# A change to a kernel

A Trainium2 kernel in Tile. Each change is traced through the code before it is run; then its result is given, and at the end why.

## The inputs

From the reference program:

~~~python
D_MODEL = 1024
BATCH = 1
SEQ = 512
DEPTH = 2
CHUNK = 64
Q_BLOCK = 128
ATT_HEADS = 8
ATT_HEAD_DIM = 64
IDX_HEADS = 8
IDX_DIM = 64
TOPK_MAX = 256
ROPE_THETA = 500000.0
ROPE_FRACTION_DIV = 4
GLA_HEADS = 4
GLA_DK = 128
GLA_DV = 256
GLA_GATE_RANK = 16
GLA_TAU = 16.0
D_FF = 2816
CONV_WIDTH = 3
LN_EPS = 1e-5
DN_ALPHA = (2.0 * DEPTH) ** 0.25
DN_BETA = (8.0 * DEPTH) ** -0.25
ATT_WIDTH = ATT_HEADS * ATT_HEAD_DIM
IDXQ_WIDTH = IDX_HEADS * IDX_DIM
GLA_K_WIDTH = GLA_HEADS * GLA_DK
GLA_V_WIDTH = GLA_HEADS * GLA_DV
IN_SPLITS = (ATT_WIDTH, ATT_WIDTH, ATT_WIDTH,
             IDXQ_WIDTH, IDX_DIM, IDX_HEADS,
             GLA_K_WIDTH, GLA_K_WIDTH, GLA_V_WIDTH, GLA_GATE_RANK, GLA_V_WIDTH,
             D_MODEL, D_MODEL)
IN_WIDTH = sum(IN_SPLITS)
kernel_name = "hybrid_dsa_gla_convffn_deepnorm"
F32 = jnp.float32
_drawn_inputs = setup_inputs
def setup_inputs(seed: int = 0) -> dict:
    key = jax.random.key(seed)
    ks = jax.random.split(key, 20)
    L, D = DEPTH, D_MODEL
    nrm = lambda k, shape, s: jax.random.normal(k, shape, F32) * s
    x = jax.random.normal(ks[0], (BATCH, SEQ, D), F32)
    offs = jax.random.randint(ks[1], (BATCH, 1), 0, 64) * CHUNK
    positions = (offs + jnp.arange(SEQ, dtype=jnp.int32)[None, :]).astype(jnp.int32)
    return {
        "x": x,
        "positions": positions,
        "w_in": nrm(ks[2], (L, D, IN_WIDTH), D ** -0.5),
        "gla_w_gate": nrm(ks[3], (L, GLA_GATE_RANK, GLA_K_WIDTH), GLA_GATE_RANK ** -0.5),
        "gla_b_gate": nrm(ks[4], (L, GLA_K_WIDTH), 0.1) + 1.0,
        "gla_norm_g": 1.0 + nrm(ks[5], (L, GLA_V_WIDTH), 0.02),
        "p_attn": nrm(ks[6], (L, ATT_WIDTH, D), ATT_WIDTH ** -0.5),
        "p_gla": nrm(ks[7], (L, GLA_V_WIDTH, D), GLA_V_WIDTH ** -0.5),
        "w_mix_out": nrm(ks[8], (L, D, D), DN_BETA * D ** -0.5),
        "b_mix_out": nrm(ks[9], (L, D), 0.02),
        "ln1_g": 1.0 + nrm(ks[10], (L, D), 0.02),
        "ln1_b": nrm(ks[11], (L, D), 0.02),
        "w_up": nrm(ks[12], (L, D, 2 * D_FF), D ** -0.5),
        "conv_w": nrm(ks[13], (L, CONV_WIDTH, 2 * D_FF), CONV_WIDTH ** -0.5),
        "conv_b": nrm(ks[14], (L, 2 * D_FF), 0.02),
        "w_down": nrm(ks[15], (L, D_FF, D), DN_BETA * D_FF ** -0.5),
        "ln2_g": 1.0 + nrm(ks[16], (L, D), 0.02),
        "ln2_b": nrm(ks[17], (L, D), 0.02),
    }
def setup_inputs(seed=0):
    import zlib
    import numpy as np
    out = dict(_drawn_inputs(seed))
    spreads = {}
    factors = {'gla_w_gate': 3.309, 'gla_b_gate': 6.229, 'gla_norm_g': 8.0, 'conv_b': 5.879}
    for name, (base, spread) in spreads.items():
        noise = np.random.default_rng([zlib.crc32(name.encode()), seed]).standard_normal(out[name].shape)
        drawn = base * np.exp(spread * noise) if base else spread * noise
        out[name] = __import__('jax').numpy.asarray(drawn.astype(out[name].dtype))
    for name, factor in factors.items():
        out[name] = (out[name] * factor).astype(out[name].dtype)
    return out
~~~

## The kernel

This version passes the check below. Parts that the changes do not touch are left out, as marked.

~~~python
import math
from contextlib import ExitStack
import numpy as np
import concourse.bass as bass
import concourse.bacc as bacc
import concourse.tile as tile
from concourse import mybir
from concourse.masks import make_identity
F32 = mybir.dt.float32
F32R = mybir.dt.float32r
I32 = mybir.dt.int32
AF = mybir.ActivationFunctionType
ALU = mybir.AluOpType
PSUM = bass.MemoryType.PSUM
DRAM = bass.MemoryType.DRAM
D, S, L = 1024, 512, 2
KT = D // 128
TB = S // 128
HEADS, HD = 8, 64
GH, DK, DV = 4, 128, 256
RANK = 16
FF = 2816
NF = FF // 128
TOPK = 128
EPS = 1e-5
ALPHA = (2.0 * L) ** 0.25
IK0 = 32
NSM = IK0 + 64 + 8
THETA = 500000.0
NEG = -1e30
OUT_OF_REACH = -1e38
TAKEN = -3e38
ROPED = ("iq", "aq", "ak")
TM_CHUNKS = ["iq", "gk", "gv0", "gv1", "aq", "ak", "av"]
COL = {"aq": 0, "ak": 512, "av": 1024, "iq": 1536, "ik": 2048, "iw": 2112, "gq": 2120, "gk": 2632,
       "gv0": 3144, "gv1": 3656, "glr": 4168, "gr": 4184, "ga": 5208, "gb": 6232}
FM = {"gq": 0, "gr": 4, "ga": 12, "gb": 20, "pgla": 28, "up": 36}
NFM = 36 + 2 * NF
KA = 14
def two_pi_parts():
    parts, rest = [], 2 * math.pi
    for _ in range(3):
        m, e = math.frexp(rest)
        c = math.floor(m * 4096) / 4096 * 2.0 ** e
        parts.append(c)
        rest -= c
    parts.append(float(np.float32(rest)))
    return parts
class Trunk:
    def __init__(self, ctx, tc, a, out):
        self.tc, self.nc, self.a, self.out = tc, tc.nc, a, out
        pool = lambda n, b, **k: ctx.enter_context(tc.tile_pool(name=n, bufs=b, **k))
# ... lines 53 to 68 left out
    def name(self, p):
        self.uid += 1
        return f"{p}{self.uid}"
    def u(self, dt=F32R, shape=(128, 2, 512)):
        return self.big.tile(list(shape), dt, name=self.name("u"), tag="u")
    def h(self, tag="h", bufs=None):
        return self.half.tile([128, 512], F32, name=self.name(tag), tag=tag, bufs=bufs)
    def small(self, shape, dt=F32, tag="s", bufs=None):
        return self.tiny.tile(list(shape), dt, name=self.name(tag), tag=tag, bufs=bufs)
    def mid(self):
        return self.lay.tile([128, 2, 256], F32R, name=self.name("mid"), tag="mid", bufs=3)
    def bank(self, pool):
        return pool.tile([128, 512], F32, name=self.name("ps"), tag="ps")
    def spawn(self, gen, rate=1):
        t = [gen, rate, False]
        self.tasks.append(t)
        return t
    def step(self, t):
        try:
            next(t[0])
        except StopIteration:
            t[2] = True
            self.tasks.remove(t)
    def tick(self):
        for t in list(self.tasks):
            for _ in range(t[1]):
                if not t[2]:
                    self.step(t)
    def finish(self, *ts):
        while any(not t[2] for t in ts):
            for t in ts:
                if not t[2]:
                    self.step(t)
    def plan(self, key, src, n=1024):
        self.seq.append((key, src, n))
    def pump(self, ahead, parts=None):
        while self.nsp < len(self.seq) and len(self.ready) < ahead:
            key, src, n = self.seq[self.nsp]
            self.nsp += 1
            raw = self.wraw.tile([128, n], F32, name=self.name("raw"), tag="raw")
            self.nc.sync.dma_start(raw.rearrange(src[1], **src[2]) if src[1] else raw, src[0])
            w = self.wsp.tile([128, 2, n], F32R, name=self.name("w"), tag="w")
            with self.tc.high_priority():
                for c in parts or (slice(0, n),):
                    self.split(w[:, 0, c], w[:, 1, c], raw[:, c])
            self.ready.append((key, w))
    def weight(self, key, keep=0):
        self.pump(4 + keep)
        k, w = self.ready.pop(0)
        assert k == key, (k, key)
        return w
    def split(self, hi, lo, src):
        first = self.nc.scalar.copy(hi, src)
        self.nc.vector.tensor_sub(lo, src, hi.bitcast(F32))
        return first
    def mm3(self, out, lh, ll, rh, rl, start, stop, high_first=False):
        mm = self.nc.tensor.matmul
        if high_first:
            mm(out, lh, rh, start=start, stop=False)
            mm(out, ll, rh, start=False, stop=False)
            mm(out, lh, rl, start=False, stop=stop)
            return
        mm(out, lh, rl, start=start, stop=False)
        mm(out, ll, rh, start=False, stop=False)
        mm(out, lh, rh, start=False, stop=stop)
    def fm_tile(self, w, tok=(0, S), ps=None):
        if ps is None:
            ps = self.bank(self.acc)
        t0, t1 = tok
        for k in range(KT):
            self.mm3(ps[:, t0:t1], w[:, 0, k * 128:(k + 1) * 128], w[:, 1, k * 128:(k + 1) * 128],
                     self.xT[:, k, 0, t0:t1], self.xT[:, k, 1, t0:t1], k == 0, k == KT - 1)
            if k % 2:
                self.tick()
        return ps
    def tm_chunk(self, l, chunk, evac, k_outer=False):
        ps = [self.bank(self.acc) for _ in range(TB)]
        for g in range(4):
            w = self.weight((l, chunk, g)).rearrange("p z (k n) -> p z k n", k=2)
            def mm(tb, kk):
                k, c = 2 * g + kk, slice(tb * 128, (tb + 1) * 128)
                self.mm3(ps[tb], self.xT[:, k, 0, c], self.xT[:, k, 1, c], w[:, 0, kk], w[:, 1, kk],
                         k == 0, k == KT - 1, k_outer and not g)
            if k_outer:
                for tb in range(TB):
                    mm(tb, 0)
            for tb in range(TB):
# ... lines 156 to 158 left out
                if g == 3:
                    with self.tc.high_priority():
                        evac(tb, ps[tb])
    def fm_chunk(self, l, chunk, evac, t0=0):
        ps = [self.bank(self.acc) for _ in range(4)]
        for g in range(4):
            w = self.weight((l, chunk, g)).rearrange("p z (k n) -> p z k n", k=2)
            for m in range(4):
                c = slice(m * 128, (m + 1) * 128)
                for kk in range(2):
                    k = 2 * g + kk
                    self.mm3(ps[m][:, t0:], w[:, 0, kk, c], w[:, 1, kk, c], self.xT[:, k, 0, t0:],
                             self.xT[:, k, 1, t0:], k == 0, k == KT - 1)
                self.tick()
                if g == 3:
                    with self.tc.high_priority():
                        evac(m, ps[m])
    def after(self, prev, fn, *a, **k):
        if prev is None:
            return fn(*a, **k)
        with self.tc.issue_after(getattr(prev, "ins", prev)):
            return fn(*a, **k)
    def constants(self):
        nc = self.nc
        c = self.cst
        self.ident = c.tile([128, 128], F32, name="ident")
        make_identity(nc, self.ident)
        trif = self.h()
        nc.gpsimd.memset(trif[:, :128], 1.0 / 16)
        nc.gpsimd.affine_select(trif[:, :128], trif[:, :128], pattern=[[-1, 128]], base=-1, channel_multiplier=1,
                                compare_op=ALU.is_ge, fill=0.0)
        nc.gpsimd.memset(trif[64:128, 0:64], 0.0)
        nc.gpsimd.memset(trif[:, 128:262], 0.0)
        nc.gpsimd.memset(trif[0:64, 134:135], 1.0 / 16)
        nc.gpsimd.memset(trif[64:128, 135:136], 1.0 / 16)
        self.tri = c.tile([128, 128], F32R, name="tri")
        nc.vector.tensor_copy(self.tri, trif[:, :128])
        self.ends = c.tile([128, 134], F32R, name="ends")
        nc.vector.tensor_copy(self.ends, trif[:, 128:262])
        self.nhalf = c.tile([128, 16], F32, name="nhalf")
        nc.gpsimd.memset(self.nhalf, -0.5)
        self.bias0 = c.tile([128, 128], F32, name="bias0")
        nc.gpsimd.memset(self.bias0, 0.0)
        nc.gpsimd.memset(self.bias0[0:64, 64:128], NEG)
    def rope_tables(self, prev):
        nc, c = self.nc, self.cst
        v = nc.vector
        pi_ = c.tile([128, TB], I32, name="posi")
        self.after(prev, nc.scalar.dma_start, pi_, self.a["positions"])
        pf = self.small([128, TB, 1], tag="pf", bufs=1)
        v.tensor_copy(pf[:, :, 0], pi_)
        inv = self.small([128, 8], tag="inv", bufs=1)
        for i in range(8):
            v.memset(inv[:, i:i + 1], float(np.float32(THETA ** (-i * 2.0 / 16))))
        sh = [128, TB, 8]
        ang, n, kh, kl, r = (self.h()[:, :TB * 8].rearrange("p (t i) -> p t i", t=TB) for _ in range(5))
        v.tensor_tensor(ang, pf.to_broadcast(sh), inv.unsqueeze(1).to_broadcast(sh), ALU.mult)
        magic = 1.5 * 2.0 ** 23
        v.tensor_scalar(n, ang, 1.0 / (2 * math.pi), magic, op0=ALU.mult, op1=ALU.add)
        v.tensor_scalar(n, n, magic, None, op0=ALU.subtract)
        v.tensor_scalar(kh, n, magic * 512, None, op0=ALU.add)
        v.tensor_scalar(kh, kh, magic * 512, None, op0=ALU.subtract)
        v.tensor_sub(kl, n, kh)
        src = ang
        for p in two_pi_parts():
            v.scalar_tensor_tensor(r, kh, -p, src, op0=ALU.mult, op1=ALU.add)
            v.scalar_tensor_tensor(r, kl, -p, r, op0=ALU.mult, op1=ALU.add)
            src = r
        lim = 3.14159250259
        v.tensor_scalar(r, r, lim, -lim, op0=ALU.min, op1=ALU.max)
        self.cos2 = c.tile([128, TB, 1, 16], F32, name="cos2")
        self.sin2 = c.tile([128, TB, 1, 16], F32, name="sin2")
        nc.scalar.activation(self.sin2[:, :, 0, 8:16], r, AF.Sin)
        nc.scalar.activation(kh, r, AF.Sin, scale=0.5)
        v.tensor_scalar(self.sin2[:, :, 0, 0:8], self.sin2[:, :, 0, 8:16], -1.0, None, op0=ALU.mult)
        v.tensor_mul(kl, kh, kh)
        for j in range(2):
            v.tensor_scalar(self.cos2[:, :, 0, j * 8:j * 8 + 8], kl, -2.0, 1.0, op0=ALU.mult, op1=ALU.add)
    def table_task(self):
        nc = self.nc
        self.ropeT = self.cst.tile([128, 2, S], F32, name="ropeT")
        sh = [128, TB, 8, 8]
        for _ in range(8):
            yield
        for z, parts in enumerate(((self.cos2, 0, 1), (self.sin2, 1, 0))):
            t = self.h()
            tv = t.rearrange("p (t r h) -> p t r h", t=TB, h=HEADS)
            for j in range(2):
                src = parts[0][:, :, 0, 8 * parts[1 + j]:8 * parts[1 + j] + 8]
                nc.vector.tensor_copy(tv[:, :, 8 * j:8 * j + 8], src.unsqueeze(3).to_broadcast(sh))
            yield
            ps = self.bank(self.tps)
            for tb in range(TB):
                nc.tensor.transpose(ps[:, tb * 128:(tb + 1) * 128], t[:, tb * 128:(tb + 1) * 128], self.ident)
            nc.scalar.copy(self.ropeT[:, z], ps)
            yield
    def rope(self, x, tb, heads):
        v = self.nc.vector
        sh = [128, heads, 16]
        cs, sn = self.cos2[:, tb].to_broadcast(sh), self.sin2[:, tb]
        p = self.small([128, heads, 16], tag="ra", bufs=1)
        q = self.small([128, heads, 16], tag="rb", bufs=1)
        v.tensor_mul(p, x[:, :, 0:16], cs)
        half = [128, heads, 8]
        v.tensor_mul(q[:, :, 0:8], x[:, :, 8:16], sn[:, :, 0:8].to_broadcast(half))
        v.tensor_mul(q[:, :, 8:16], x[:, :, 0:8], sn[:, :, 8:16].to_broadcast(half))
        v.tensor_add(x[:, :, 0:16], p, q)
    def layer_consts(self, l, prev=None):
        nc, a = self.nc, self.a
        raw = self.h()
        nc.gpsimd.memset(raw[:96], 0.0)
        for r in (0, 32, 64):
            prev = self.after(prev, nc.scalar.dma_start, raw[r:r + RANK + 1, :], a["w_gate"][l])
        self.wgate_raw = raw
        self.normg = self.lay.tile([128, 8], F32, name=self.name("ng"), tag="ng")
        prev = self.after(prev, nc.scalar.dma_start, self.normg, a["norm_g"][l])
        self.convw = self.lay.tile([128, 2 * NF, 3], F32, name=self.name("cw"), tag="cw")
        prev = self.after(prev, nc.scalar.dma_start, self.convw, a["conv_w"][l])
        self.convb = self.lay.tile([128, 2 * NF], F32, name=self.name("cb"), tag="cb")
        prev = self.after(prev, nc.scalar.dma_start, self.convb, a["conv_b"][l])
    def row(self, name, l):
        t = self.u(F32, (128, 1024))
        self.nc.scalar.dma_start(t, self.a[name][l:l + 1, :].to_broadcast([128, 1024]))
        return t
    def rstd_steps(self, var, n, wait=0):
        v = self.nc.vector
        ve, r, t = (self.small([128, 16], tag="rs")[:, :n] for _ in range(3))
        v.tensor_scalar(ve, var, EPS, None, op0=ALU.add)
        self.nc.gpsimd.tensor_tensor(r, ve, self.nhalf[:, :n], ALU.pow)
        for _ in range(wait):
            yield
        v.tensor_mul(t, r, r)
        v.tensor_mul(t, t, ve)
        v.tensor_scalar(t, t, -0.5, 1.5, op0=ALU.mult, op1=ALU.add)
        v.tensor_mul(r, r, t)
        return r
    def rstd(self, var, n):
        try:
            next(self.rstd_steps(var, n))
        except StopIteration as e:
            return e.value
    def plan_all(self, l):
        a = self.a
        P = self.plan
        fm = lambda m: P((l, "fm", m), (a["w_fm"][l, m], None))
        small = lambda: P((l, "small"), (a["w_small"][l], None), KT * NSM)
        for c in self.order[l]:
            if c == "small":
                small()
            elif c.startswith("gq"):
                fm(FM["gq"] + int(c[2:]))
            else:
                for g in range(4):
                    P((l, c, g), (a["w_tm"][l, TM_CHUNKS.index(c), g], None))
# ... lines 313 to 341 left out
    def do_small(self, l, pool):
        nc = self.nc
        w = self.weight((l, "small")).rearrange("p z (k m) -> p z k m", k=KT)
        ps = self.bank(pool)
        for k in range(KT):
            self.mm3(ps[:NSM], w[:, 0, k], w[:, 1, k], self.xT[:, k, 0], self.xT[:, k, 1], k == 0, k == KT - 1)
        self.sm = self.h()
        nc.scalar.copy(self.sm[:NSM], ps[:NSM])
        gl = self.gl
        nc.scalar.copy(gl[:RANK], ps[:RANK])
        nc.scalar.copy(gl[64:64 + RANK], ps[:RANK])
        nc.vector.tensor_sub(gl[32:32 + RANK], ps[:RANK], gl[:RANK].bitcast(F32))
        raw = self.wgate_raw
        self.wgate = self.h("r", 2).bitcast(F32R)
        nc.scalar.copy(self.wgate[:96], raw[:96])
        nc.vector.tensor_sub(self.wgate[64:96], raw[64:96], self.wgate[64:96].bitcast(F32))
    def decay_task(self):
        nc = self.nc
        self.dec = self.lay.tile([128, GH, 8], F32, name=self.name("dec"), tag="dec")
        ab, mn = [self.u(F32) for _ in range(2)], [self.u(F32) for _ in range(2)]
        last = None
        act = nc.scalar.activation
        for i in range(2):
            for j in range(2):
                tb = 2 * i + j
                z = self.bank(self.sps)
                nc.tensor.matmul(z, self.gl[:96, tb * 128:(tb + 1) * 128], self.wgate[:96],
                                 start=True, stop=True)
                act(ab[i][:, j], z, AF.Abs)
                nc.vector.tensor_scalar(mn[i][:, j], z, 0.0, None, op0=ALU.min)
                yield
            last = self.after(last, act, ab[i], ab[i], AF.Exp, scale=-1.0)
        tot = self.bank(self.tps)
        self.expE = [self.u(F32) for _ in range(2)]
        def parts(tb):
            lt = self.u()
            self.split(lt[:, 0], lt[:, 1], mn[tb // 2][:, tb % 2])
            return lt
        last = self.after(last, act, ab[0], ab[0], AF.Ln, bias=1.0)
        nc.vector.tensor_sub(mn[0][:, 0], mn[0][:, 0], ab[0][:, 0])
        ahead = parts(0)
        nc.vector.tensor_sub(mn[0][:, 1], mn[0][:, 1], ab[0][:, 1])
        last = self.after(last, act, ab[1], ab[1], AF.Ln, bias=1.0)
        nc.vector.tensor_sub(mn[1], mn[1], ab[1])
        for _ in range(9):
            yield
        for tb in range(TB):
            lt = ahead
            if tb < TB - 1:
                ahead = parts(tb + 1)
            e = self.bank(self.sps)
            for z in (1, 0):
                nc.tensor.matmul(e, self.tri, lt[:, z], start=z == 1, stop=z == 0)
            for z in (1, 0):
                nc.tensor.matmul(tot, self.ends[:, 6 - 2 * tb:134 - 2 * tb], lt[:, z], start=tb == 0 and z == 1,
                                 stop=tb == TB - 1 and z == 0)
            last = self.after(last, act, self.expE[tb // 2][:, tb % 2], e, AF.Exp)
            yield
            yield
        t = self.h()
        nc.scalar.copy(t[:32], tot[:32])
        ps = self.bank(self.tps)
        for h in range(GH):
            nc.tensor.transpose(ps[:, h * 32:(h + 1) * 32], t[:32, h * DK:(h + 1) * DK], self.ident[:32, :32])
        act(self.dec, ps[:, :GH * 32].rearrange("p (h c) -> p h c", h=GH)[:, :, :8], AF.Exp)
        yield
    def ik_task(self):
        nc = self.nc
        yield
        ps = self.bank(self.tps)
        for tb in range(TB):
            nc.tensor.transpose(ps[:, tb * 128:tb * 128 + NSM], self.sm[:NSM, tb * 128:(tb + 1) * 128],
                                self.ident[:NSM, :NSM])
        t = self.h()
        tv = t.rearrange("p (t f) -> p t f", t=TB)
        nc.scalar.copy(tv[:, :, 0:NSM - IK0], ps.rearrange("p (t f) -> p t f", t=TB)[:, :, IK0:NSM])
        self.iw = self.small([128, TB, HEADS], tag="iw", bufs=1)
        nc.vector.tensor_scalar(self.iw, tv[:, :, 64:64 + HEADS], HEADS ** -0.5, None, op0=ALU.mult)
        yield
        for tb in range(TB):
            self.rope(tv[:, tb, 0:64].unsqueeze(1), tb, 1)
        nc.vector.tensor_copy(tv[:, :, 64:128], tv[:, :, 0:64])
        yield
        ps = self.bank(self.tps)
        for tb in range(TB):
            nc.tensor.transpose(ps[:, tb * 128:(tb + 1) * 128], tv[:, tb], self.ident)
        self.ikT = self.u()
        self.split(self.ikT[:, 0], self.ikT[:, 1], ps)
        yield
    def staged(self, dr, late=False, cut=0):
        nc = self.nc
        v = nc.vector
        rows = dr.rearrange("(z m p) n -> m p z n", z=2, m=4)
        held = []
        def write(m, src):
            t = self.u()
            self.split(t[:, 0, cut:], t[:, 1, cut:], src[:, cut:])
            nc.gpsimd.dma_start(rows[m][:, :, cut:], t[:, :, cut:].bitcast(F32))
        def turn(src):
            self.finish(self.tables)
            x, y = self.h(), self.h()
            c = slice(cut, S)
            v.tensor_mul(x[:, c], src[:, c], self.ropeT[:, 0, c])
            v.tensor_mul(y[:64, c], src[64:, c], self.ropeT[64:, 1, c])
            v.tensor_mul(y[64:, c], src[:64, c], self.ropeT[:64, 1, c])
            v.tensor_add(x[:, c], x[:, c], y[:, c])
            return x
        def later(raw):
            x = turn(raw)
            yield
            write(0, x)
            yield
        def evac(m, ps):
            if m == 0 and late:
                raw = self.h()
                nc.scalar.copy(raw, ps)
                self.rotation = later(raw)
            elif m == 0:
                held.append(turn(ps))
            else:
                write(m, ps)
                if m == 1 and held:
                    write(0, held[0])
        return evac
    def load_task(self, dr, dst, low=None, cut=0):
        rows = dr.rearrange("(q h) n -> q h n", h=HEADS)
        load = self.nc.gpsimd.dma_start
        if low is not None:
            yield from self.rotation
        for _ in range(4):
            yield
        for hp in range(4):
            src = rows[:, 2 * hp:2 * hp + 2]
            t = self.u()
            if low is None:
                load(t[:, :, cut:].bitcast(F32), src[:, :, cut:])
            else:
                lo = self.u()
                for j in range(2):
                    load(t[64 * j:64 * j + 64].bitcast(F32), src[:64])
                    load(lo[64 * j:64 * j + 64].bitcast(F32), src[64:])
                low.append(lo)
            yield
            yield
            dst.append(t)
        for _ in range(2):
            yield
    def headwise(self, ps):
        t = self.u(F32R, (128, HEADS, 2, 64))
        self.split(t[:, :, 0], t[:, :, 1], ps.rearrange("p (h d) -> p h d", h=HEADS))
        return t.rearrange("p h z d -> p h (z d)")
    def mm2(self, out, q, k, kl):
        mm = self.nc.tensor.matmul
        mm(out, q, k, start=True, stop=False)
        mm(out, q, kl, start=False, stop=True)
    def index_task(self, iqT, deps):
        for d in deps:
            while not d[2]:
                yield
        nc = self.nc
        score = {}
        for qb in range(TB - 1, 0, -1):
            n = 128 * (qb + 1)
            sc = self.lay.tile([128, n], F32, name=self.name("sc"), tag=f"sc{qb}")
            score[qb] = sc
            q = slice(qb * 128, (qb + 1) * 128)
            for h in range(HEADS):
                ps = self.bank(self.sps)
                self.mm2(ps[:, :n], iqT[h // 2][:, h % 2, q], self.ikT[:, 0, :n], self.ikT[:, 1, :n])
                t = self.h("r", 2)
                nc.scalar.activation(t[:, :n], ps[:, :n], AF.Relu, scale=HD ** -0.5)
                w = self.iw[:, qb, h:h + 1]
                if h == 0:
                    nc.vector.tensor_scalar(sc, t[:, :n], w, None, op0=ALU.mult)
                else:
                    nc.vector.scalar_tensor_tensor(sc, t[:, :n], w, sc, op0=ALU.mult, op1=ALU.add)
                yield
            nc.vector.memset(sc[0:64, n - 64:n], OUT_OF_REACH)
        self.bias = {0: self.bias0}
        for qb in range(TB - 1, 0, -1):
            sc = score[qb]
            for r in range(TOPK // 8):
                m8 = self.small([128, 8], tag="m8")
                nc.vector.max(m8, sc)
                nc.vector.match_replace(sc, m8, sc, TAKEN)
                yield
            nc.vector.tensor_scalar(sc, sc, -2e38, NEG, op0=ALU.is_gt, op1=ALU.mult)
            self.bias[qb] = sc
            yield
    def scan_task(self, h0):
        while h0 and 0 not in self.read_done:
            yield
        nc = self.nc
        hs = (h0, h0 + 1)
        on = [self.u(F32, (128, 2, 2, DV)) for _ in range(2)]
        mv = self.small([128, TB, 2, 2], tag="mv")
        states = [self.h().rearrange("p (h v) -> p h v", h=2) for _ in range(2)]
        halves = (slice(0, 64), slice(64, 128))
        def update(tb):
            kd, gv = self.kd[tb], self.gv[h0 // 2][tb]
            kv = [self.bank(self.tps).rearrange("p (h v) -> p h v", h=2) for _ in halves]
            for i, h in enumerate(hs):
                kc, col = slice(h * DK, (h + 1) * DK), slice(i * DV, (i + 1) * DV)
                for n, (x, y) in enumerate(((0, 1), (1, 0), (0, 0))):
                    for p, o in zip(halves, kv):
                        nc.tensor.matmul(o[:, i], kd[p, x, kc], gv[p, y, col], start=n == 0, stop=n == 2)
            ss = []
            for j, o in enumerate(kv):
                c = 2 * tb + j
                with self.tc.high_priority():
                    t = self.u(F32R, (128, 2, 2, DV))
                    if c == 0:
                        self.split(t[:, 0], t[:, 1], o)
                        nc.vector.tensor_copy(states[1], o)
                    else:
                        old, state = states[c % 2], states[1 - c % 2]
                        for i, h in enumerate(hs):
                            nc.vector.scalar_tensor_tensor(state[:, i], old[:, i], self.dec[:, h, c:c + 1], o[:, i],
                                                           op0=ALU.mult, op1=ALU.add)
                        self.split(t[:, 0], t[:, 1], state)
                    ss.append(t)
            return ss
        def read(tb, j, ss):
            q, p = slice(tb * 128, (tb + 1) * 128), halves[j]
            o = self.bank(self.sps).rearrange("p (h v) -> p h v", h=2)
            for i, h in enumerate(hs):
                gq = self.gq[h]
                self.mm3(o[:, i], gq[:, 0, q], gq[:, 1, q], ss[:, 0, i], ss[:, 1, i], True, True)
            nc.scalar.copy(on[tb // 2][p, tb % 2], o[p])
            if j:
                for i in range(2):
                    bs = self.small([128, 6], tag="bs")
                    nc.vector.bn_stats(bs, on[tb // 2][:, tb % 2, i])
                    nc.vector.bn_aggr(mv[:, tb, i], bs)
        for tb in range(TB):
            ss = update(tb)
            for j in range(2):
                for _ in range(3 - j):
                    yield
                read(tb, j, ss[j])
            yield
        self.read_done.add(h0)
        yield
        r = yield from self.rstd_steps(mv[:, :, :, 1].rearrange("p t h -> p (t h)"), 2 * TB, 2)
        shift = self.small([128, 2 * TB], tag="sh", bufs=2)
        nc.vector.scalar_tensor_tensor(shift, mv[:, :, :, 0].rearrange("p t h -> p (t h)"), -1.0, r, op0=ALU.mult,
                                       op1=ALU.mult)
        yield
        for tb in range(TB):
            for i in range(2):
                x, j = on[tb // 2][:, tb % 2, i], 2 * tb + i
                nc.scalar.activation(x, x, AF.Identity, scale=r[:, j:j + 1], bias=shift[:, j:j + 1])
                yield
        for i, h in enumerate(hs):
            self.on[h] = [on[tb // 2][:, tb % 2, i] for tb in range(TB)]
    def softmax_steps(self, h, qT, kT, out):
        nc = self.nc
        hp = h // 2
        wide, slim = self.u(F32, (128, 1024)), self.h()
        at = {0: slim[:, 256:384], 1: slim[:, :256], 2: wide[:, 512:896], 3: wide[:, :512]}
        for qb in range(TB):
            n = 128 * (qb + 1)
            q = slice(qb * 128, (qb + 1) * 128)
            ps = self.bank(self.sps)
            k = kT[hp][:, h % 2, :n]
            nc.tensor.matmul(ps[:, :n], qT[hp][:, h % 2, q], k, start=True, stop=False)
            nc.tensor.matmul(ps[:, :n], self.ql[hp][:, h % 2, q], k, start=False, stop=True)
            lg = at[qb]
            mx = self.small([128, 4], tag="mx")
            nc.vector.tensor_tensor_reduce(out=lg, in0=ps[:, :n], in1=self.bias[qb], scale=1.0, scalar=TAKEN,
                                           op0=ALU.add, op1=ALU.max, accum_out=mx[:, 0:1])
            nc.vector.tensor_scalar(mx[:, 1:2], mx[:, 0:1], -(HD ** -0.5), None, op0=ALU.mult)
            nc.scalar.activation(lg, lg, AF.Exp, bias=mx[:, 1:2], scale=HD ** -0.5, accum_out=mx[:, 2:3])
            nc.vector.reciprocal(mx[:, 3:4], mx[:, 2:3])
            nc.vector.tensor_scalar(lg, lg, mx[:, 3:4], None, op0=ALU.mult)
            out.append(lg)
            yield
    def values_steps(self, h, P, V):
        nc = self.nc
        hp, p = h // 2, slice(64 * (h % 2), 64 * (h % 2) + 64)
        if h % 2 == 0:
            self.attnT[hp] = self.u()
        at = self.attnT[hp]
        PT = []
        for sb in range(TB):
            if sb == 0:
                pt = self.u()
            elif sb == 1:
                pt = self.lay.tile([128, 2, 384], F32R, name=self.name("pt"), tag="pt1")
            else:
                pt = self.mid()[:, :, :S - sb * 128]
            ps = self.bank(self.tps)
            for qb in range(sb, TB):
                nc.tensor.transpose(ps[:, qb * 128:(qb + 1) * 128], P[qb][:, sb * 128:(sb + 1) * 128], self.ident)
            self.split(pt[:, 0], pt[:, 1], ps[:, sb * 128:])
            PT.append(pt)
            yield
        ps = self.bank(self.sps)
        mm = nc.tensor.matmul
        for sb in range(TB):
            out, v, last = ps[:, sb * 128:], V[sb][:, h], sb == TB - 1
            if not sb:
                mm(out, v, PT[sb][:, 0], start=True, stop=False)
            mm(out[:64], v[:, :64], PT[sb][:, 1], start=False, stop=False)
            if sb:
                mm(out, v, PT[sb][:, 0], start=False, stop=last)
        low = self.h()
        nc.scalar.copy(low[:64], ps[64:])
        nc.vector.tensor_add(low[p], ps[:64], low[:64])
        self.split(at[p, 0], at[p, 1], low[p])
        yield
    def attention_task(self, qT, kT, V, deps):
        for d in deps:
            while not d[2]:
                yield
        prev = None
        for h in range(HEADS):
            while len(kT) <= h // 2:
                yield
            P = []
            yield from self.softmax_steps(h, qT, kT, P)
            if prev:
                yield from self.values_steps(h - 1, prev, V)
            prev = P
        yield from self.values_steps(HEADS - 1, prev, V)
    def gr_tile(self, l, k):
        if k % 2 == 0:
            self.gr.append(self.u(F32))
        self.nc.scalar.copy(self.gr[k // 2][:, k % 2], self.fm_tile(self.weight((l, "fm", FM["gr"] + k))))
    def gated_task(self):
        nc = self.nc
# ... lines 673 to 694 left out
        ya = self.bank(self.acc)
        w = self.wpa[:, :, m % 2]
        for k in range(4):
            self.mm3(ya, w[:, 0, k], w[:, 1, k], self.attnT[k][:, 0], self.attnT[k][:, 1], k == 0, k == 3)
        nc.vector.tensor_mul(sa, ya, sa)
        self.sa[m] = sa
    def merge_b(self, l, m):
        nc = self.nc
        yb = self.bank(self.acc)
        w = self.weight((l, "fm", FM["pgla"] + m))
        for k in range(KT):
            c = slice(k * 128, (k + 1) * 128)
            self.mm3(yb, w[:, 0, c], w[:, 1, c], self.oT[k][:, 0], self.oT[k][:, 1], k == 0, k == KT - 1)
        gb = self.fm_tile(self.weight((l, "fm", FM["gb"] + m)))
        sb = self.h()
        nc.scalar.activation(sb, gb, AF.Sigmoid)
        nc.vector.tensor_mul(sb, yb, sb)
        nc.vector.tensor_add(sb, self.sa[m], sb)
        mg = self.u()
        self.split(mg[:, 0], mg[:, 1], sb)
        self.merged.append(mg)
    MERGE = ["a0", "a1", "b0", "a2", "b1", "a3", "b2", "a4", "b3", "a5", "b4", "a6", "b5", "a7", "b6", "b7"]
    def norm_task(self, tb, g, b, wait):
        nc = self.nc
        x = self.x[tb]
        bs = self.small([128, 2, 6], tag="bs2")
        for j in range(2):
            nc.vector.bn_stats(bs[:, j], x[:, j * 512:(j + 1) * 512])
        mv = self.small([128, 2], tag="mv2")
        nc.vector.bn_aggr(mv, bs)
        r = self.rstd(mv[:, 1:2], 1)
        for j in range(2):
            c = slice(j * 512, (j + 1) * 512)
            nc.vector.scalar_tensor_tensor(x[:, c], x[:, c], mv[:, 0:1], g[:, c], op0=ALU.subtract, op1=ALU.mult)
            nc.vector.scalar_tensor_tensor(x[:, c], x[:, c], r, b[:, c], op0=ALU.mult, op1=ALU.add)
        for _ in range(wait):
            yield
        for j in range(2):
            ps = self.bank(self.tps)
            for k in range(4):
                nc.tensor.transpose(ps[:, k * 128:(k + 1) * 128], x[:, (4 * j + k) * 128:(4 * j + k + 1) * 128],
                                    self.ident)
            xt = self.xT[:, 4 * j:4 * j + 4, :, tb * 128:(tb + 1) * 128]
            self.split(xt[:, :, 0], xt[:, :, 1], ps.rearrange("p (k t) -> p k t", k=4))
            yield
    def norm_out(self, tb, g, b):
        nc = self.nc
        x = self.x[tb]
        cs = [slice(256 * j, 256 * j + 256) for j in range(4)]
        bs = self.small([128, 4, 6], tag="bs4", bufs=2)
        with self.tc.high_priority():
            for j, c in enumerate(cs):
                nc.vector.bn_stats(bs[:, j], x[:, c])
            mv = self.small([128, 2], tag="mv2")
            nc.vector.bn_aggr(mv, bs)
            ve, r, t = (self.small([128, 16], tag="rs")[:, :1] for _ in range(3))
            nc.vector.tensor_scalar(ve, mv[:, 1:2], EPS, None, op0=ALU.add)
            prev = nc.gpsimd.tensor_tensor(r, ve, self.nhalf[:, :1], ALU.pow)
        for c in (slice(0, 512), slice(512, 1024)):
            nc.vector.scalar_tensor_tensor(x[:, c], x[:, c], mv[:, 0:1], g[:, c], op0=ALU.subtract, op1=ALU.mult)
        nc.vector.tensor_mul(t, r, r)
        nc.vector.tensor_mul(t, t, ve)
        nc.vector.tensor_scalar(t, t, -0.5, 1.5, op0=ALU.mult, op1=ALU.add)
        nc.vector.tensor_mul(r, r, t)
        for j, c in enumerate(cs):
            nc.vector.scalar_tensor_tensor(x[:, c], x[:, c], r, b[:, c], op0=ALU.mult, op1=ALU.add)
            (nc.scalar if j % 2 else nc.sync).dma_start(self.out[tb * 128:(tb + 1) * 128, c], x[:, c])
        yield
    def mixer(self, l):
        nc = self.nc
        iqT, qT, kT, V = [], [], [], {}
        self.ql = []
        dr = {c: self.dram.tile([2 * 4 * 128, S], F32, name=f"{c}{l}") for c in ROPED}
        self.kd, self.gv, self.gq, self.on = {}, {0: {}, 1: {}}, {}, {}
        scans, self.read_done = [], set()
        self.gl = self.u(F32R, (128, 512))
        nc.gpsimd.memset(self.gl[:96].bitcast(F32), 1.0)
        nc.gpsimd.memset(self.gl[32:64].bitcast(F32), 0.0)
        idx = dct = ikt = None
        if l == 0:
            self.tables = self.spawn(self.table_task())
        else:
            self.gq_halves(l)
        self.attnT = {}
        for c in self.order[l]:
            if c == "small":
                self.do_small(l, self.sps)
                ikt = self.spawn(self.ik_task())
                dct = self.spawn(self.decay_task())
            elif c == "iq":
                self.fm_chunk(l, c, self.staged(dr[c], cut=128), 128)
                iqt = self.spawn(self.load_task(dr[c], iqT, cut=128))
                idx = self.spawn(self.index_task(iqT, [ikt, iqt]))
            elif c == "gk":
                def evac(tb, ps):
                    self.finish(dct)
                    t = self.expE[tb // 2][:, tb % 2]
                    nc.vector.tensor_mul(t, ps, t)
                    self.kd[tb] = self.u()
                    self.split(self.kd[tb][:, 0], self.kd[tb][:, 1], t)
                self.tm_chunk(l, c, evac)
            elif c.startswith("gq"):
                if l == 0:
                    h = int(c[2:])
                    self.keep_gq(h, self.fm_tile(self.weight((l, "fm", FM["gq"] + h))))
            elif c.startswith("gv") or c == "av":
                dst = V if c == "av" else self.gv[int(c[2])]
                def evac(tb, ps):
                    if c == "av":
                        dst[tb] = self.headwise(ps)
                    else:
                        dst[tb] = self.u()
                        self.split(dst[tb][:, 0], dst[tb][:, 1], ps)
                self.tm_chunk(l, c, evac, k_outer=c == self.order[0][0] and l == 0)
            else:
                self.fm_chunk(l, c, self.staged(dr[c], late=c == "aq"))
                self.spawn(self.load_task(dr[c], *((qT, self.ql) if c == "aq" else (kT,))))
            if c == ("gk", "gv0")[l] or c == "gv1":
                scans.append(self.spawn(self.scan_task(2 * len(scans))))
        self.finish(*scans)
        att = self.spawn(self.attention_task(qT, kT, V, [idx]), 2)
        self.gr, self.oT, self.sa, self.merged = [], [], {}, []
        for k in range(8):
            self.gr_tile(l, k)
        self.finish(att)
        gated = self.spawn(self.gated_task(), 2)
        for what, m in self.MERGE:
            if what + m == "a4":
                bo = self.row("b_mix_out", l)
            if what == "a":
                self.merge_a(l, int(m))
            else:
                self.finish(gated)
                self.merge_b(l, int(m))
        self.x = []
        for tb in range(TB):
            t = self.u(F32, (128, 1024))
            nc.scalar.dma_start(t, self.a["x"][tb * 128:(tb + 1) * 128, :] if l == 0 else self.xs[tb])
            self.x.append(t)
        g, b = self.row("ln1_g", l), self.row("ln1_b", l)
        for tb in range(TB):
            nc.vector.scalar_tensor_tensor(self.x[tb], self.x[tb], ALPHA, bo, op0=ALU.mult, op1=ALU.add)
        self.closing(l, "wout", self.merged, 0, KT, lambda tb: self.norm_task(tb, g, b, (5, 5, 6, 11)[tb]))
    def keep_gq(self, h, ps):
        t = self.u()
        self.nc.scalar.mul(t[:, 0], ps, DK ** -0.5)
        self.nc.vector.scalar_tensor_tensor(t[:, 1], ps, DK ** -0.5, t[:, 0].bitcast(F32), op0=ALU.mult,
                                            op1=ALU.subtract)
        self.gq[h] = t
    def gq_halves(self, l):
        ws, pss = [], [self.bank(self.acc) for _ in range(GH)]
        for tok in ((0, 256), (256, 512)):
            self.finish(*self.norms[tok[0] // 128:tok[1] // 128])
            for h in range(GH):
                if not tok[0]:
                    ws.append(self.weight((l, "fm", FM["gq"] + h)))
                self.fm_tile(ws[h], tok, pss[h])
                if tok[0]:
                    with self.tc.high_priority():
                        self.keep_gq(h, pss[h])
    def closing(self, l, key, src, k0, k1, norm):
        nc = self.nc
        def mm(ps, tb, k, w, f=slice(0, 512)):
            c = slice(tb * 128, (tb + 1) * 128)
            w = w.rearrange("p z (k n) -> p z k n", k=2)[:, :, :, f]
            for kk in range(2):
                self.mm3(ps[:, f], src[k + kk][:, 0, c], src[k + kk][:, 1, c], w[:, 0, kk], w[:, 1, kk], k + kk == k0,
                         k + kk == k1 - 1)
        def add(ps, tb, n):
            f = slice(n * 512, (n + 1) * 512)
            nc.vector.tensor_add(self.x[tb][:, f], ps, self.x[tb][:, f])
        self.norms = []
        ps = [self.bank(self.acc) for _ in range(TB)]
# ... lines 868 to 875 left out
        for tb in range(TB):
# ... lines 877 to 884 left out
            else:
                for k in range(k0, k1, 2):
                    if not tb:
                        ws[k] = self.weight((l, key, 1, k))
                    mm(ps, tb, k, ws[k])
# ... lines 890 to 893 left out
    def conv(self, m, ps):
        nc = self.nc
        c = self.h()
        w = self.convw
        nc.scalar.activation(c, ps, AF.Identity, scale=w[:, m, 2:3], bias=self.convb[:, m:m + 1])
        nc.vector.scalar_tensor_tensor(c[:, 1:], ps[:, :S - 1], w[:, m, 1:2], c[:, 1:], op0=ALU.mult, op1=ALU.add)
        nc.vector.scalar_tensor_tensor(c[:, 2:], ps[:, :S - 2], w[:, m, 0:1], c[:, 2:], op0=ALU.mult, op1=ALU.add)
        return c
# ... lines 902 to 914 left out
    def ffn(self, l):
# ... lines 916 to 919 left out
        for tok in ((0, 256), (256, 512)):
            self.finish(*self.norms[tok[0] // 128:tok[1] // 128])
            for m in range(4):
                if not tok[0]:
                    ws.append(self.weight((l, "fm", FM["up"] + m)))
                self.fm_tile(ws[m], tok, pss[m])
# ... lines 926 to 947 left out
        if l < L - 1:
            self.xs = {}
            for tb in range(TB):
                self.xs[tb] = self.dram.tile([128, D], F32, name=f"xs{tb}")
                nc.scalar.dma_start(self.xs[tb], self.x[tb])
    def run(self):
# ... lines 954 to 956 left out
        ps = self.bank(self.sps)
        for _ in range(8):
            nc.tensor.matmul(ps, warm[:, 0, :128], warm[:, 0], start=True, stop=True)
        nc.scalar.copy(warm[:, 1, :8], warm[:, 0, :8].bitcast(F32))
        for l in range(L):
            self.plan_all(l)
        self.xT = self.cst.tile([128, KT, 2, S], F32R, name="xT")
        raws = [self.u(F32) for _ in range(4)]
        with self.tc.high_priority():
            key, src, n = self.seq[0]
            self.nsp = 1
            raw = self.wraw.tile([128, n], F32, name=self.name("raw"), tag="raw")
            w = self.wsp.tile([128, 2, n], F32R, name=self.name("w"), tag="w")
            for k in range(2):
                c = slice(512 * k, 512 * k + 512)
                nc.sync.dma_start(raws[0][:, k], self.a["xT"][k])
                nc.sync.dma_start(raw[:, c], src[0][:, c])
                self.split(self.xT[:, k, 0], self.xT[:, k, 1], raws[0][:, k])
                self.split(w[:, 0, c], w[:, 1, c], raw[:, c])
            self.ready.append((key, w))
            for g in range(1, 4):
# ... lines 978 to 1012 left out
def kernel(**inputs):
    from concourse.bass_utils import run_bass_kernel_spmd as _run
    arrays = layout(inputs)
    nc = bacc.Bacc("TRN2", target_bir_lowering=False, num_devices=1)
    a = {k: nc.dram_tensor("in_" + k, v.shape, mybir.dt.from_np(v.dtype), kind="ExternalInput").ap()
         for k, v in arrays.items()}
    out = nc.dram_tensor("out_0", (S, D), F32, kind="ExternalOutput").ap()
    with tile.TileContext(nc) as tc, ExitStack() as ctx:
        Trunk(ctx, tc, a, out).run()
    r = _run(nc, [{"in_" + k: v for k, v in arrays.items()}], core_ids=[0])
    return r.results[0]["out_0"].reshape(1, S, D)
~~~

## The check

Each version is built for the chip and then run in the instruction-level simulator with its race detector on. The run must end, and the outputs must be finite and agree with the reference within bounds. A version can fail by a data race, a semaphore race, a deadlock, NaN or inf, wrong values, a read of memory that it has not written, or a refusal by the build. The simulator fills memory that was never written with NaN and refuses most reads of bytes that still belong to an earlier tile. Tile gives a tile its slot at its first write; tiles of one tag take their slots in the order in which the code first writes them, while other ready work may be reordered; a deadlock over slots is found when the kernel is built.

## Change 1, to the kernel above

~~~diff
--- before.py
+++ after.py
@@ -238,7 +238,7 @@
         nc = self.nc
         self.ropeT = self.cst.tile([128, 2, S], F32, name="ropeT")
         sh = [128, TB, 8, 8]
-        for _ in range(8):
+        for _ in range(14):
             yield
         for z, parts in enumerate(((self.cos2, 0, 1), (self.sin2, 1, 0))):
             t = self.h()
@@ -466,8 +466,9 @@
     def load_task(self, dr, dst, low=None, cut=0):
         rows = dr.rearrange("(q h) n -> q h n", h=HEADS)
         load = self.nc.gpsimd.dma_start
-        if low is not None:
-            yield from self.rotation
+        if self.rotation:
+            turning, self.rotation = self.rotation, None
+            yield from turning
         for _ in range(4):
             yield
         for hp in range(4):
@@ -582,11 +583,12 @@
             yield
         self.read_done.add(h0)
         yield
-        r = yield from self.rstd_steps(mv[:, :, :, 1].rearrange("p t h -> p (t h)"), 2 * TB, 2)
+        r = yield from self.rstd_steps(mv[:, :, :, 1].rearrange("p t h -> p (t h)"), 2 * TB, 5)
         shift = self.small([128, 2 * TB], tag="sh", bufs=2)
         nc.vector.scalar_tensor_tensor(shift, mv[:, :, :, 0].rearrange("p t h -> p (t h)"), -1.0, r, op0=ALU.mult,
                                        op1=ALU.mult)
-        yield
+        for _ in range(4):
+            yield
         for tb in range(TB):
             for i in range(2):
                 x, j = on[tb // 2][:, tb % 2, i], 2 * tb + i
@@ -763,7 +765,7 @@
     def mixer(self, l):
         nc = self.nc
         iqT, qT, kT, V = [], [], [], {}
-        self.ql = []
+        self.ql, self.rotation = [], None
         dr = {c: self.dram.tile([2 * 4 * 128, S], F32, name=f"{c}{l}") for c in ROPED}
         self.kd, self.gv, self.gq, self.on = {}, {0: {}, 1: {}}, {}, {}
         scans, self.read_done = [], set()
@@ -782,7 +784,7 @@
                 ikt = self.spawn(self.ik_task())
                 dct = self.spawn(self.decay_task())
             elif c == "iq":
-                self.fm_chunk(l, c, self.staged(dr[c], cut=128), 128)
+                self.fm_chunk(l, c, self.staged(dr[c], True, 128), 128)
                 iqt = self.spawn(self.load_task(dr[c], iqT, cut=128))
                 idx = self.spawn(self.index_task(iqT, [ikt, iqt]))
             elif c == "gk":
~~~

### Trace

1. The hunks, in diff order.
 - `table_task`: the opening wait goes from 8 yields to 14. It moves the first writes of two `h` tiles, two `tps` banks and `ropeT`.
 - `load_task`: the `low is not None` gate becomes a take-and-clear of `self.rotation`. It touches the DRAM tiles in `dr` and tag `u`.
 - `scan_task`: the `rstd_steps` wait goes from 2 to 5, and one yield becomes four. It touches tags `rs`, `sh` and `mv`.
 - `mixer`: `self.rotation` is set to None at the start of each layer.
 - `mixer`, branch `iq`: `staged(dr[c], cut=128)` becomes `staged(dr[c], True, 128)`, so `late=True` and `cut=128`. It touches one `acc` bank, an `h` tile and the DRAM rows of part 0.

2. `table_task`, 14 yields. Could a reader of `ropeT` be emitted before its writer? The only printed reader of `ropeT` is `turn`, which opens with `self.finish(self.tables)`. That loop steps the task until it is done, however many yields remain. `turn` may now run inside a load task's step, which means a nested `step` of another generator. `table_task` never calls `turn`, so no generator re-enters itself. If `tick` has already copied its list, a finished task carries flag `t[2]` and is skipped by `if not t[2]`. In layer 1 the same finished task object makes `finish` return at once. The longer wait changes only the point of emission.

3. `load_task` and `self.rotation`. Who writes the name before the first read? `mixer` sets it to None, and `evac` at m == 0 sets it to `later(raw)`. In `fm_chunk`, `evac` runs at g == 3, before the spawn of that chunk's load task. First case, `iq`: `self.rotation` holds the generator, and the task takes it at its first step and leaves None. Second case, `aq`: `late=c == "aq"` sets it again, and its own load task takes it. Third case, `ak`: `late` is False, so its task finds None unless another generator is still untaken.

4. Could a later chunk overwrite an untaken generator? A spawned load task has its first step at the next `tick`. `fm_chunk` ticks after each m of g 0, which is many ticks before the next `evac` at g == 3. The `iq` generator is therefore taken before the next `evac` can set the name. An `ak` task spawned after an `aq` one also comes later in the task list, so the `aq` one takes first. The hand-over closes on the `self.tick()` inside `fm_chunk`.

5. DRAM order for `iq`. `write(1..3, ps)` issue in `evac`; `write(0, x)` issues in `later`, between its two yields. The load task runs `yield from turning` to the end, then four yields, then the loads. So all four row groups are written in program order before `load(t[:, :, cut:]...)`, and Tile tracks the tile in DRAM and supplies the waits. Columns 0:128 are neither written nor read there: `rows[m][:, :, cut:]` on one side, `src[:, :, cut:]` on the other. `index_task` runs qb from 3 to 1, so q covers columns 128 to 511 only. That is consistent.

6. `scan_task`. The added yields separate the pow on GpSimd from its readers. The `rs` tiles now live longer. Could the second scan's `rs` allocations overlap the first's? The second scan waits for `0 in self.read_done`, then yields 3 + 2 + 1 = 6 per block, 24 in all, before its own `rstd_steps`. The first needs about 1 + 5 + 4 + 8 = 18 yields after `read_done`. They do not overlap by this count; the pool depth of `rs` is in the left-out `__init__`. `finish(*scans)` still drains both.

7. Now the `iq` call, with `late=True` and `cut=128`. What does the new path read? The call is `self.fm_chunk(l, c, self.staged(dr[c], True, 128), 128)`, so t0 = 128. In `fm_chunk` every matmul writes `ps[m][:, t0:]`, that is columns 128 to 511 of a [128, 512] fp32 bank, or bytes 512 to 2047 of each partition's 2 KiB. Trip by trip: g = 0, m = 0, k = 0 starts with `start=True` on columns 128:512; g = 1 and g = 2 add k = 2 to 5 to the same columns; g = 3 ends with k = 7 and `stop=True`. No printed line writes columns 0:128 of that tile.

8. `evac(0, ps)` formerly went to `held.append(turn(ps))`. There `c = slice(cut, S)` limits every read of `src` to `src[:, c]`, `src[64:, c]` or `src[:64, c]`, columns 128 to 511. `write` likewise uses `src[:, cut:]`. Now the first arm is taken: `raw = self.h()` and `nc.scalar.copy(raw, ps)`. Both operands are whole tiles. The copy reads columns 0 to 511, including the 128 columns no matmul wrote.

9. Could the start flag have written or cleared those columns? By the Trainium skill's PSUM page, `first_mm` clears the has-written bits over the bank but not the data, and the bytes outside the output keep what they held. So the 128 columns hold whatever the bank had before.

10. What did the bank hold? `self.order` is in a part left out of the print. The printed line `k_outer=c == self.order[0][0] and l == 0` sits in the `gv`/`av` branch, which suggests that layer 0 opens with a token-major chunk. Such a chunk takes four banks of `acc` and writes them whole through `self.mm3(ps[tb], ...)`. The `iq` tile then occupies a bank whose columns 0:128 either still belong to an earlier tile or, if that bank was not yet used, were never written. Either way it is a read of bytes this tile does not own.

11. Does the unused result rescue it? `later` calls `turn(raw)`, which reads only columns 128 on, so the bad values never reach an output. The read itself by the copy remains, and the simulator refuses a read of another tile's bytes at that instruction. The `aq` use of the same arm is whole: `fm_chunk` there has t0 = 0 and cut = 0.

12. Other side of the new arm: `nc.scalar.copy` from PSUM to SBUF is legal for the scalar engine, and `h` tiles are fp32 [128, 512]. `raw` is held across yields, one more `h` tile; the depth of tag `h` is in the left-out `__init__`, so nothing is claimed there.

13. Weighing. The waits, the rotation hand-over and the DRAM order hold on the printed lines. The whole-bank copy in the `iq` `evac` is met on every schedule, at the first `iq` chunk of layer 0, because no line writes columns 0:128. Stale bytes give a refused read. A slot deadlock over `h` or `u` is possible but not shown. The forecast is a failure by a read of memory not written by this tile.

Verdict before the run: it reads memory that it has not written, or goes out of bounds (chance of passing: 4 in 100).

### Result

The version read memory that it had not written, or went out of bounds.

~~~text
RuntimeError: Attempt to read data for psum tensor ps49_405 (id: 8) accessed memory that's potentially conflicting with
  - ps28_230 (line 81, 
~~~

## Trying a fix

Steps 7, 8 and 10 found this fault. The message names PSUM tile ps49_405, likely the `iq` bank of part 0, against ps28_230, an earlier tile allocated at line 81, in `bank`; the list is cut after that entry. `nc.scalar.copy(raw, ps)` reads columns 0 to 127, which no matmul wrote. The copy has to start at `cut`.

~~~diff
--- before.py
+++ after.py
@@ -455,5 +455,5 @@
             if m == 0 and late:
                 raw = self.h()
-                nc.scalar.copy(raw, ps)
+                nc.scalar.copy(raw[:, cut:], ps[:, cut:])
                 self.rotation = later(raw)
             elif m == 0:
~~~

With `cut=128` the copy reads columns 128 to 511, the ones that the matmuls wrote; `turn` and `write` read `raw` and its product from column 128 on, so the unwritten part of `raw` is never touched. With `cut=0` the `aq` copy is unchanged. What remains is the risk the refusal may have hidden: a race or wrong values later in the run. A pass is likely. Chance of passing: 86 in 100.

The patched version passed the check.

The run confirms that starting the copy at `cut` clears the refusal, and no slot deadlock over `h`, `u` or `rs` followed. It does not test the rotation hand-over or the added waits alone, and the patched version was not run on a chip. The patch cures the fault, adds no order and gives up no part of the change. The printed code shows no other place to mend: `turn` and `write` already slice from `cut`.

## Why change 1 failed

The deciding rule, that most reads of bytes that still belong to an earlier tile are refused, comes from the check, and it holds even where no later line uses the values.

Before change 1 `iq` was not late, and `turn(ps)` read only `c = slice(cut, S)`. The late arm served `aq` alone, with t0 = 0 and `cut=0`.

On a chip the values would likely be unharmed (not run): `turn` and `write` use only columns from `cut` on, and by the PSUM page `first_mm` clears bits, not data, so the copy would only fetch stale numbers that nobody reads.

The trace in hindsight. Steps 7 and 8 decided it.

Step 6 is slightly off: "24 in all, before its own `rstd_steps`". The four blocks give 24 yields, and the yield after `self.read_done.add(h0)` makes 25. Its 18 for the first scan is right, and its conclusion stands.

Step 10 left open whether the bank held an earlier tile or was never used, guessing from the left-out `self.order`; the message shows that an earlier tile had held it.

The doubts of steps 12 and 13 over slots of `h` and `u` are settled for the build: the patched version keeps the extra `raw` tile and passed. It also keeps the hand-over of steps 3 to 5 and the waits of steps 2 and 6.

To carry over. When a call newly enters a branch written for full-width tiles, compare the columns its producer writes (here `t0`) with the slice of each operand that the branch reads. A whole-tile copy can read bytes the tile never wrote even when later code ignores them.
